# A change to a kernel

A Trainium2 kernel in raw Bass. Each change is traced through the code before it is run; then its result is given, and at the end why.

## The inputs

From the reference program:

~~~python
D_MODEL = 2048
BATCH = 1
SEQ = 128
DEPTH = 2
DEC_BATCH = 1
DEC_SEQ = 256
PAST_LEN = 128
GRID_W = 64
HEAD_DIM = 64
ATTN_W = D_MODEL // 2
N_HEADS = ATTN_W // HEAD_DIM
N_KV_HEADS = 4
GQA_GROUP = N_HEADS // N_KV_HEADS
KV_W = N_KV_HEADS * HEAD_DIM
POOL_W = D_MODEL // 4
POOL_WINDOWS = (2, 4, 8, 16)
POOL_GROUPS = len(POOL_WINDOWS)
POOL_GW = POOL_W // POOL_GROUPS
CONV_W = D_MODEL // 4
CONV_K = 31
MIX_W = ATTN_W + POOL_W + CONV_W
IN_W = ATTN_W + 2 * KV_W + POOL_W + 2 * CONV_W
WINDOW = 128
BLOCK = 128
D_FF = 4 * D_MODEL
ROPE_BASE = 10000.0
EPS = 1e-6
NEG = -1e30
kernel_name = 'hybrid_pool_swa_conformer_flow_step'
_drawn_inputs = setup_inputs
def setup_inputs(seed: int = 0) -> dict:
    key = jax.random.key(seed)
    ks = jax.random.split(key, 24)
    def nrm(k, shape, scale):
        return jax.random.normal(k, shape, jnp.float32) * scale
    return {
        'x_prompt': nrm(ks[0], (BATCH, SEQ, D_MODEL), 1.0),
        'x_sample': nrm(ks[1], (DEC_BATCH, DEC_SEQ, D_MODEL), 1.0),
        'cache_k': nrm(ks[2], (DEC_BATCH, DEPTH, PAST_LEN, N_KV_HEADS, HEAD_DIM), 1.0),
        'cache_v': nrm(ks[3], (DEC_BATCH, DEPTH, PAST_LEN, N_KV_HEADS, HEAD_DIM), 1.0),
        'c': nrm(ks[4], (DEC_BATCH, D_MODEL), 1.0),
        'c_ctx': nrm(ks[5], (D_MODEL,), 1.0),
        'w_ada': nrm(ks[6], (DEPTH, D_MODEL, 6 * D_MODEL), D_MODEL ** -0.5),
        'b_ada': nrm(ks[7], (DEPTH, 6 * D_MODEL), 0.02),
        'g_pre1': 1.0 + nrm(ks[8], (DEPTH, D_MODEL), 0.02),
        'g_post1': 1.0 + nrm(ks[9], (DEPTH, D_MODEL), 0.02),
        'g_pre2': 1.0 + nrm(ks[10], (DEPTH, D_MODEL), 0.02),
        'g_post2': 1.0 + nrm(ks[11], (DEPTH, D_MODEL), 0.02),
        'w_in': nrm(ks[12], (DEPTH, D_MODEL, IN_W), D_MODEL ** -0.5),
        'sink': nrm(ks[13], (DEPTH, N_HEADS), 0.5),
        'w_pool': nrm(ks[14], (DEPTH, POOL_GROUPS, POOL_GW, POOL_GW), POOL_GW ** -0.5),
        'pool_scale': 1.0 + nrm(ks[15], (DEPTH, POOL_W), 0.1),
        'conv_dw': nrm(ks[16], (DEPTH, CONV_K, CONV_W), CONV_K ** -0.5),
        'conv_b': nrm(ks[17], (DEPTH, CONV_W), 0.02),
        'conv_ln_g': 1.0 + nrm(ks[18], (DEPTH, CONV_W), 0.02),
        'conv_ln_b': nrm(ks[19], (DEPTH, CONV_W), 0.02),
        'w_conv_pw': nrm(ks[20], (DEPTH, CONV_W, CONV_W), CONV_W ** -0.5),
        'w_out': nrm(ks[21], (DEPTH, MIX_W, D_MODEL), MIX_W ** -0.5),
        'w_mlp1': nrm(ks[22], (DEPTH, D_MODEL, D_FF), D_MODEL ** -0.5),
        'w_mlp2': nrm(ks[23], (DEPTH, D_FF, D_MODEL), D_FF ** -0.5),
    }
def setup_inputs(seed=0):
    import zlib
    import numpy as np
    out = dict(_drawn_inputs(seed))
    spreads = {}
    factors = {'g_pre1': 2.946,
     'g_post1': 4.326,
     'g_pre2': 4.622,
     'g_post2': 4.843,
     'sink': 64.0,
     'conv_b': 7.116,
     'conv_ln_g': 8.0,
     'conv_ln_b': 8.0,
     'cache_k': 8.0,
     'cache_v': 8.0}
    for name, (base, spread) in spreads.items():
        noise = np.random.default_rng([zlib.crc32(name.encode()), seed]).standard_normal(out[name].shape)
        drawn = base * np.exp(spread * noise) if base else spread * noise
        out[name] = __import__('jax').numpy.asarray(drawn.astype(out[name].dtype))
    for name, factor in factors.items():
        out[name] = (out[name] * factor).astype(out[name].dtype)
    return out
~~~

## The kernel

This version passes the check below. Parts that the changes do not touch are left out, as marked.

~~~python
from contextlib import ExitStack
import concourse.bass as bass
from concourse import mybir
F32 = mybir.dt.float32
F32R = mybir.dt.float32r
ALU = mybir.AluOpType
ACT = mybir.ActivationFunctionType
AX_X = mybir.AxisListType.X
P = 128
D = 2048
DEPTH = 2
CTX, LAT = 128, 256
TOK = CTX + LAT
GROUPS = ((0, 0, CTX), (1, CTX, TOK))
DT = D // P
# ... lines 16 to 18 left out
TAPS = 31
CONV_UNITS = 26
# ... lines 21 to 26 left out
CHUNK = 8
CHUNKS = D_FF // P // CHUNK
NC = 512
TT = TOK // P
Q_IN, Q_OUT, Q_MLP = 0, 12, 20
Q_CHUNK = 8
Q_LAYER = Q_MLP + CHUNKS * Q_CHUNK
B_IN, B_MLP = 0, 12
# ... lines 35 to 49 left out
WIDE_BLOCKS = ({0: ((0, 20, 1), (1, 0, 2), (1, 1, 2)), 4: ((1, 8, 3), (1, 9, 3), (1, 10, 3))},
               {0: ((1, 20, 1),), 4: ()})
def half_of_quad(layer, lo, blocks=3):
    return {k: 2 * s + h for s in range(min(blocks, len(WIDE_BLOCKS[layer][lo]))) for h, k in enumerate(WIDE_QUADS[s])}
def blocks_of_chunk(layer, lo, blocks=3):
    return min(blocks, len(WIDE_BLOCKS[layer][lo]))
def turn_quad(layer, lo, blocks=3):
    n = blocks_of_chunk(layer, lo, blocks)
    return WIDE_TURNS[n - 1] if n else None
def turns_before(layer, lo, i):
    return i + (TURNS + layer * (LATE_TURNS + 1) + lo)
def wide_before(layer, lo, i, slot):
    return i * len(WIDE_BLOCKS[layer][lo]) + (ADA_WIDE * layer + 3 * lo * (1 - layer) + slot)
# ... lines 63 to 69 left out
BANK_ACC, BANK_ADA = 4, 7
# ... lines 71 to 78 left out
LAT_BANKS = ((0, 1), (2, 7), (4, 5), (6, 3))
# ... lines 80 to 84 left out
STEPS = [(pair, what) for pair in range(HEADS // 2) for what in range(3)]
LAST = len(STEPS)
AHEAD = 4
ADA_STEPS = 3 * (ADA_BLOCKS - ADA_MIX) // 2
ROW_CHUNKS = (256, 384, 512, 896)
def taps_at(u):
    done = [min(4 * TAPS, -(-4 * TAPS * max(v, 0) // CONV_UNITS)) for v in (u, u + 1)]
# ... lines 92 to 98 left out
        self.engine, self.sem, self.n = engine, sem, 0
# ... lines 100 to 107 left out
def backbone(nc, x_prompt, x_sample, cache_k, cache_v, c, c_ctx, w_ada, b_ada, g_pre1, g_post1, g_pre2,
# ... lines 109 to 111 left out
    with ctx:
# ... lines 113 to 130 left out
        h_hi = new("h_hi", [DT, TOK], F32R)
        h_lo = new("h_lo", [DT, TOK], F32R)
# ... lines 133 to 137 left out
        full = new("full", [DT, TOK])
        hid_hi = at("hid_hi", [CHUNK, TOK], F32R, t_at)
        hid_lo = at("hid_lo", [CHUNK, TOK], F32R, t_at + 4 * CHUNK * TOK)
# ... lines 141 to 179 left out
        rot = at("rot", [4, LAT], F32, t_off(prob_n))
        ck = at("ck", [256], F32, t_off(prob_n + 4 * LAT))
        k_out = at("k_out", [256], F32, t_off(prob_n + 4 * LAT + 256))
        cos_t = at("cos_t", [LAT], F32, t_off(2 * prob_n))
        sin_t = at("sin_t", [LAT], F32, t_off(2 * prob_n + LAT))
# ... lines 185 to 188 left out
        rot2 = at("rot2", [4, LAT], F32, t_off(o_pw))
# ... lines 190 to 220 left out
        ps = ctx.enter_context(nc.psum_tensor("ps", [P, 8, 512], F32))
        gate_rows = nc.dram_tensor("gate_rows", [2 * DEPTH, 2, D], F32).ap()
        def sems(names):
            return [sem(n) for n in names.split()]
        raw_landed = [sem(f"raw_landed{s}") for s in range(SLOTS)]
        ada_landed = [sem(f"ada_landed{s}") for s in range(SLOTS)]
        aside_landed = [sem(f"aside_landed{s}") for s in range(SLOTS)]
        hi_ready, lo_ready, unit_used, acc_free = sems("hi_ready lo_ready unit_used acc_free")
        acc_done, acc_added, side_done, side_free = sems("acc_done acc_added side_done side_free")
        f_done, f_added, f_squared, gates_turned, gates_copied, rows_stored, gates_landed, gate_done, coefs_ready = sems(
            "f_done f_added f_squared gates_turned gates_copied rows_stored gates_landed gate_done coefs_ready")
# ... lines 232 to 237 stand in the diff
        rows_landed, sinks_landed, consts_ready = sems("rows_landed sinks_landed consts_ready")
        prompt_landed, sample_landed = sems("prompt_landed sample_landed")
        rows_turned, cond_raw, cond_sig, cond_ready, x_turned, x_copied = sems(
            "rows_turned cond_raw cond_sig cond_ready x_turned x_copied")
        x_updated, full_ready, h_hi_ready, h_ready = sems("x_updated full_ready h_hi_ready h_ready")
        conv_w_landed, pads_ready, sig_ready, conv_ready, ln_sum, cen_ready, csq_ready, csq_used = sems(
            "conv_w_landed pads_ready sig_ready conv_ready ln_sum cen_ready csq_ready csq_used")
        glu_ready, edge_landed = sems("glu_ready edge_landed")
        masks_ready = sem("masks_ready")
        lnv_ready, lnstd_ready, ln_ready, silu_sig, conv_act, pw_ready, pw_hi, pw_done = sems(
            "lnv_ready lnstd_ready ln_ready silu_sig conv_act pw_ready pw_hi pw_done")
        pool_summed, pooled, pool_mm, pool_hi, pool_done = sems("pool_summed pooled pool_mm pool_hi pool_done")
        rope_landed, cachev_landed, kv_turned, v_ready, ck_turned, ck_taken, kd_ready, kv_out = sems(
            "rope_landed cachev_landed kv_turned v_ready ck_turned ck_taken kd_ready kv_out")
        s_ready, nb_ready, s_read, p_ready, rden_ready, pn_ready, t_ready, pt_ready, o_ready, o_taken, o_hi, o_done = sems(
            "s_ready nb_ready s_read p_ready rden_ready pn_ready t_ready pt_ready o_ready o_taken o_hi o_done")
        relu_ready, sqh_ready, hidh_ready, hid_ready, facc_zero = sems("relu_ready sqh_ready hidh_ready hid_ready facc_zero")
        y_stored, c_landed, c_turned = sems("y_stored c_landed c_turned")
        dve_chain, pool_chain = sems("dve_chain pool_chain")
        def quad(layer, phase):
            return layer * Q_LAYER + phase
        def blk(layer, phase):
            return layer * B_LAYER + phase
        def per_token(t, n, lo=0, hi=TOK):
            return t[:, lo:hi].unsqueeze(1).to_broadcast([P, n, hi - lo])
        def wide(w, j):
            return w[:, j % 4, :, :].rearrange("p a b -> p (a b)").rearrange("p (k n) -> p k n", k=2)
        def tokens(t):
            return slice(P * t, P * t + P)
        def ctx_turned(p, g):
            return 8 * (p - 1) + g + 1
# ... lines 269 to 277 stand in the diff
            def load_unit(j, q, src, skew=0):
                sp.wait_ge(lo_ready, 4 * q + (j - 3 + skew))
                sp.dma_start(raw[:, j % 4, :, :], src).then_inc(raw_landed[j % 4], 16)
            def load_wide(j, q, w, layer, row, col, wait=True):
                if wait:
# ... lines 283 to 290 left out
            def load_ada_late(b, j):
                sp.wait_ge(ada_used, wide_before(0, 4, 3, 2) * 8 + (4 * (ADA_BLOCKS + b) + j - 3))
                src = w_ada[1, 1024 * b + 2 * P * j:1024 * b + 2 * P * j + 2 * P, LATE_BLOCK * NC:LATE_BLOCK * NC + NC]
                sp.dma_start(wide(ada_raw, j), src.rearrange("(k p) n -> p k n", p=P)).then_inc(ada_landed[j], 16)
            def load_ada_wide(layer, lo, i, b, j):
                sp.wait_ge(ada_used, wide_before(layer, lo, i, 0) * 8 + (4 * (ADA_BLOCKS + b) + j - 3))
                of, begin, step = WIDE_BLOCKS[layer][lo][b // 2]
                src = w_ada[of, 1024 * (b % 2) + 2 * P * j:1024 * (b % 2) + 2 * P * j + 2 * P, bass.ds(i * (step * NC) + begin * NC, NC)]
# ... lines 299 to 301 left out
            def load_blocks(layer, w, q, col, ada, first_ada=False):
                for j in range(8):
                    load_unit(j, q, part(w, layer, 512 * (j % 4), col + UC * (j // 4)))
                    if ada is not None and j >= 4:
                        load_ada(0, ada, 0, j % 4)
                    elif ada is not None and not first_ada:
                        load_ada(0, ada - 2, 1, j)
# ... lines 309 to 399 left out
        def _(pool):
# ... lines 401 to 410 left out
            def ctx_lows(p):
                for g in range(4):
                    kts = slice(4 * g, 4 * g + 4)
# ... lines 414 to 417 left out
                    nc.gpsimd.tensor_tensor(h_lo[:, kts, tokens(0)], full[:, kts, tokens(0)], h_hi[:, kts, tokens(0)].bitcast(F32),
                                            ALU.subtract).then_inc(ctx_lo, 1)
            for layer in range(DEPTH):
                if layer == 0:
                    pool.wait_ge(h_ready, 8)
                else:
                    ctx_lows(2 * layer)
                    pool.wait_ge(ctx_lo, 4 * 2 * layer)
                    pool.wait_ge(norm_lo, 4 * 2 * layer)
# ... lines 427 to 443 left out
                pool.wait_ge(acc_free, blk(layer, 6))
# ... lines 445 to 470 left out
                done = layer * LAST
                def normalise(s):
                    n, k = (TOK if STEPS[s][1] else CTX), s % 2
                    pool.wait_ge(rden_ready, done + s + 1)
                    nc.gpsimd.tensor_tensor(prob[:, k, :, 0:n], prob[:, k, :, 0:n], rden[:, k, :].unsqueeze(2).to_broadcast([P, 2, n]),
                                            ALU.mult).then_inc(pn_ready, 1)
                def out_low(s):
                    pair, what = STEPS[s]
                    pool.wait_ge(o_hi, done + s + 1)
                    nc.gpsimd.tensor_tensor(h_lo[:, pair, tokens(what)], o_sb[:, s % 2, :], h_hi[:, pair, tokens(what)].bitcast(F32),
                                            ALU.subtract).then_inc(o_done, 1)
# ... lines 482 to 487 left out
                pool.wait_ge(ctx_lo, 4 * (2 * layer + 1))
                pool.wait_ge(norm_lo, 4 * (2 * layer + 1))
# ... lines 490 to 492 left out
        def _(act):
            def w_high(j, q, to=None):
                act.wait_ge(raw_landed[j % 4], 16 * (q + (j // 4 + 1)))
                dst = w_hi if to is None else to
                nc.scalar.activation(dst[:, j % 4, :, :], raw[:, j % 4, :, :], ACT.Copy).then_inc(hi_ready, 1)
# ... lines 498 to 526 left out
            def copy_out(pair, tile):
                nc.scalar.activation(z[:, bass.ds(tile, 2), :], ps[:, 2 * pair:2 * pair + 2, 0:TOK], ACT.Copy).then_inc(acc_free, 1)
            def two_out(tile):
                return {3: lambda: copy_out(0, tile), 7: lambda: copy_out(1, tile + 2)}
            def h_high(i):
                act.wait_ge(full_ready, i + 1)
                nc.scalar.activation(h_hi[:, 2 * i:2 * i + 2, :], full[:, 2 * i:2 * i + 2, :], ACT.Copy).then_inc(h_hi_ready, 1)
# ... lines 534 to 552 left out
            def modulate(kt, a, b, src, layer, k, shift):
                return nc.scalar.activation(full[:, kt, a:b], src, ACT.Identity, scale=coef[:, k, kt, a // P > 0:(a // P > 0) + 1],
                                            bias=mods[:, layer, shift + kt, a // P > 0:(a // P > 0) + 1])
            def modulate_ctx(p, g, *how):
                act.wait_ge(xt_ready, ctx_turned(p, g))
                for i in range(4):
                    last = modulate(4 * g + i, 0, CTX, ps[:, CTX_BANKS[g], P * i:P * i + P], *how)
                last.then_inc(full_act, 1)
            def modulate_lat(p, g, *how):
                act.wait_ge(xt_ready, lat_turned(p, g))
# ... lines 563 to 568 stand in the diff
            def high_lat(p, g):
                act.wait_ge(full_act, lat_full(p, g))
                act.wait_ge(full_dve, lat_full(p, g))
                nc.scalar.activation(h_hi[:, 4 * g:4 * g + 4, CTX:TOK], full[:, 4 * g:4 * g + 4, CTX:TOK], ACT.Copy).then_inc(norm_hi, 1)
            def close_stage(r, q, layer, k, shift):
                p, how = r + 1, (layer, k, shift)
# ... lines 575 to 581 left out
                square_x(r, 1)
                square_f(r, 3, 2)
                root_x(p, 1)
                root_f(r, 2)
                act.wait_ge(coefs_ready, 2 * r + 2)
                modulate_ctx(p, 0, *how)
# ... lines 588 to 596 stand in the diff
                act.wait_ge(unit_used, 4 * q + 4)
                w_high(3, q + 1)
                high_ctx(p, 2)
                modulate_lat(p, 2, *how)
                high_lat(p, 2)
                high_ctx(p, 3)
                modulate_lat(p, 3, *how)
                high_lat(p, 3)
# ... lines 605 to 622 left out
            for g in range(12):
                b, j = divmod(g, 4)
                act.wait_ge(x_turned, g + 1)
                nc.scalar.activation(full[:, 4 * j:4 * j + 4, P * b:P * b + P],
                                     ps[:, X_BANKS[g % 2], :].rearrange("p (t n) -> p t n", n=P), ACT.Copy).then_inc(x_copied, 1)
# ... lines 628 to 632 left out
            for layer in range(DEPTH):
# ... lines 634 to 641 left out
                else:
                    with act.Fori(0, 2) as i:
                        eight_units(quad(layer, Q_IN) + i * 2, two_out(i * 4 + CA0))
                act.wait_ge(acc_free, blk(layer, 4))
                nc.scalar.activation(z[:, CG0:CG0 + 4, :], z[:, CG0:CG0 + 4, :], ACT.Sigmoid).then_inc(sig_ready, 1)
                for k, tile in enumerate((PU0, K0, Q0)):
                    eight_units(quad(layer, Q_IN + 4) + k * 2, two_out(tile))
# ... lines 649 to 670 left out
                nc.scalar.activation(vt[:, 2, :], ps[:, 5, 0:256], ACT.Copy).then_inc(v_ready, 1)
                nc.scalar.activation(k_out[:, :], ps[:, 5, 256:512], ACT.Copy).then_inc(v_ready, 1)
                store_gates(2 * layer)
                for t in range(4):
                    act.wait_ge(pw_ready, 4 * layer + t + 1)
                    nc.scalar.activation(h_hi[:, 12 + t, :], ps[:, t, 0:TOK], ACT.Copy).then_inc(pw_hi, 1)
                done = layer * LAST
                def exps(s):
                    pair, what = STEPS[s]
                    n, k = (TOK if what else CTX), s % 2
                    act.wait_ge(nb_ready, done + s + 1)
                    if done + s >= 2:
                        act.wait_ge(t_ready, done + s - 1)
# ... lines 684 to 688 left out
                def out_high(s):
                    pair, what = STEPS[s]
                    act.wait_ge(o_taken, done + s + 1)
                    nc.scalar.activation(h_hi[:, pair, tokens(what)], o_sb[:, s % 2, :], ACT.Copy).then_inc(o_hi, 1)
                def side_copy(n, t):
                    if t < 2:
                        act.wait_ge(side_done, 8 * layer + 2 * n + t + 1)
                    else:
                        act.wait_ge(unit_used, 4 * (quad(layer, Q_OUT) + n) + 4)
# ... lines 698 to 700 left out
                    nc.scalar.activation(dst, ps[:, BANK_ACC + t, :], ACT.Copy).then_inc(side_free, 1)
# ... lines 702 to 723 left out
                def relu_out(pair, tile, ch, b):
                    hidden = ch * 4 + b
                    nc.scalar.activation(z[:, 16:18, :], ps[:, 2 * pair:2 * pair + 2, 0:TOK], ACT.Relu).then_inc(acc_free, 1)
                    act.wait_ge(acc_free, blk(layer, B_MLP + 1) + ch * B_CHUNK + b)
                    act.wait_ge(hid_ready, hidden + (32 * layer + 1))
                    nc.scalar.activation(z[:, 18:20, :], z[:, 16:18, :], ACT.Square).then_inc(sqh_ready, 1)
                    act.wait_ge(sqh_ready, hidden + (32 * layer + 1))
                    nc.scalar.activation(hid_hi[:, bass.ds(tile, 2), :], z[:, 18:20, :], ACT.Copy).then_inc(hidh_ready, 1)
# ... lines 732 to 745 left out
                act.wait_ge(hid_ready, 32 * (layer + 1) + 1)
# ... lines 747 to 754 left out
        def _(dve):
            chain = Chain(dve, dve_chain)
            nc.vector.memset(rden[:, 0, 1:2], 0.0).then_inc(hid_ready, 1)
            for i in range(TT):
                nc.vector.memset(row_sum[:, i // 2, i % 2:i % 2 + 1], 0.0).then_inc(acc_added, 1)
            def w_low(j, q, spare=False, skew=0):
                high, low = (e_hi, e_lo) if spare else (w_hi, w_lo)
                dve.wait_ge(hi_ready, 4 * q + (j + 1 + skew))
                nc.vector.tensor_tensor(low[:, j % 4, :, :], raw[:, j % 4, :, :], high[:, j % 4, :, :].bitcast(F32),
                                        ALU.subtract).then_inc(lo_ready, 1)
# ... lines 765 to 780 left out
            def products(block, b, j, mark0, turned, turns, slot):
                n, k0 = block * 2 + (ADA_BLOCKS + b), mark0 + 3 * (4 * b + j)
                begin = b % 2 == 0 and j == 0
# ... lines 784 to 815 left out
            def chunk_mods(layer, lo, i, n):
                for slot in range(n):
                    of, begin, step = WIDE_BLOCKS[layer][lo][slot]
                    block_mods(turns_before(layer, lo, i), n, slot, of, i * (4 * step) + 4 * begin)
            def eight_units(q, before=None, after=None, prefetch=8):
                for j in range(8):
# ... lines 822 to 825 left out
                    for f in (after or {}).get(j, ()):
# ... lines 827 to 865 left out
            def modulate(kt, a, b, src, layer, k, shift):
                return nc.vector.tensor_scalar(full[:, kt, a:b], src, coef[:, k, kt, a // P > 0:(a // P > 0) + 1],
                                               mods[:, layer, shift + kt, a // P > 0:(a // P > 0) + 1], ALU.mult, ALU.add)
            def modulate_ctx(p, g, *how):
                dve.wait_ge(xt_ready, ctx_turned(p, g))
                for i in range(4):
                    last = modulate(4 * g + i, 0, CTX, ps[:, CTX_BANKS[g], P * i:P * i + P], *how)
                last.then_inc(full_dve, 1)
            def modulate_lat(p, g, *how):
                dve.wait_ge(xt_ready, lat_turned(p, g))
# ... lines 876 to 881 stand in the diff
                nc.vector.tensor_tensor(h_lo[:, kts, CTX:TOK], full[:, kts, CTX:TOK], h_hi[:, kts, CTX:TOK].bitcast(F32),
                                        ALU.subtract).then_inc(norm_lo, 1)
            def last_quad(r, n):
                return quad(r // 2, Q_OUT + 4 if r % 2 == 0 else Q_MLP + (CHUNKS - 1) * Q_CHUNK + 4) + n
            def close_stage(r, before, layer, k, shift, q):
                p, how = r + 1, (layer, k, shift)
# ... lines 888 to 894 left out
                    sum_squares_x(r, t - 1)
                    sum_squares_f(r, t)
                    norm_x(p, t - 1)
                    update_x(r, t)
                dve.wait_ge(coefs_ready, 2 * r + 2)
# ... lines 900 to 908 stand in the diff
                for g in (2, 3):
                    modulate_lat(p, g, *how)
                    low_lat(p, g)
            def turned_gates(r, bank, col):
                dve.wait_ge(gates_turned, r + 1)
# ... lines 914 to 947 left out
            def rows_mods(n):
                tile = DT * (n % 2) + 4 * (n // 2)
                dve.wait_ge(ada_turned, 2 * n + 2)
                for b in range(2):
                    kts = slice(tile + 2 * b, tile + 2 * b + 2)
                    nc.vector.tensor_tensor(mods[:, 0, kts, :],
                                            ps[:, ADA_FIRST[n % 2], 4 * b:4 * b + 4].rearrange("p (t g) -> p t g", g=2),
                                            pb[:, 0, kts].unsqueeze(2).to_broadcast([P, 2, 2]), ALU.add).then_inc(mods_ready, 1)
            def first_rows(c):
                quad_kts = slice(4 * c, 4 * c + 4)
# ... lines 958 to 970 left out
                for i in (2 * c, 2 * c + 1):
                    kts = slice(2 * i, 2 * i + 2)
# ... lines 973 to 975 left out
                    nc.vector.tensor_tensor(h_lo[:, kts, :], full[:, kts, :], h_hi[:, kts, :].bitcast(F32),
                                            ALU.subtract).then_inc(h_ready, 1)
# ... lines 978 to 982 left out
            for layer in range(DEPTH):
# ... lines 984 to 1015 left out
                for i in range(3):
                    after = {j: [lambda c=c: tap(c) for c in taps_at(8 * i + j)] for j in range(8)}
# ... lines 1018 to 1027 left out
                def center():
                    dve.wait_ge(ln_sum, layer + 1)
                    chain.link(nc.vector.tensor_scalar(rstd[:, :], ps[:, BANK_SUM, 0:TOK], 1.0 / 512, None, ALU.mult))
                    nc.vector.tensor_tensor(act_in[:, :, :], conv[:, :, :], per_token(rstd, 4), ALU.subtract).then_inc(cen_ready, 1)
# ... lines 1032 to 1052 left out
                def pool_low():
                    for g in range(4):
                        dve.wait_ge(pool_hi, 4 * layer + g + 1)
                        nc.vector.scalar_tensor_tensor(out=h_lo[:, 8 + g, :], in0=ps[:, g, 0:TOK],
                                                       scalar=pa[:, layer, POOL_S + g:POOL_S + g + 1],
                                                       in1=h_hi[:, 8 + g, :].bitcast(F32), op0=ALU.mult, op1=ALU.subtract).then_inc(pool_done, 1)
# ... lines 1059 to 1081 left out
                after = {j: [lambda c=c: tap(c) for c in taps_at(24 + j)] for j in range(8)}
# ... lines 1083 to 1090 left out
                for t in range(4):
                    dve.wait_ge(pw_hi, 4 * layer + t + 1)
                    nc.vector.tensor_tensor(h_lo[:, 12 + t, :], ps[:, t, 0:TOK], h_hi[:, 12 + t, :].bitcast(F32), ALU.subtract).then_inc(pw_done, 1)
                dve.wait_ge(masks_ready, 2 * (layer + 1))
                done = layer * LAST
                def stats(s):
                    pair, what = STEPS[s]
                    k = s % 2
                    dve.wait_ge(s_ready, done + s + 1)
# ... lines 1100 to 1106 left out
                    nc.vector.tensor_tensor(sink_in[:, k, :], nbias[:, k, :], nsinks[:, layer, 2 * pair:2 * pair + 2], ALU.subtract).then_inc(nb_ready, 1)
                def denominator(s):
                    k = s % 2
                    dve.wait_ge(p_ready, done + s + 1)
                    chain.link(nc.vector.tensor_tensor(row_sum[:, k, :], row_sum[:, k, :], sink_e[:, k, :], ALU.add))
                    nc.vector.reciprocal(rden[:, k, :], row_sum[:, k, :]).then_inc(rden_ready, 1)
                def turned_out(s):
                    pair, what = STEPS[s]
                    dve.wait_ge(t_ready, done + s + 1)
# ... lines 1116 to 1120 left out
                def take_out(s):
                    dve.wait_ge(o_ready, done + s + 1)
                    if done + s >= 2:
                        dve.wait_ge(o_done, done + s - 1)
# ... lines 1125 to 1170 left out
                def hidden_low(tile, n):
                    dve.wait_ge(hidh_ready, n + 1)
                    nc.vector.tensor_tensor(hid_lo[:, bass.ds(tile, 2), :], z[:, 18:20, :], hid_hi[:, bass.ds(tile, 2), :].bitcast(F32),
                                            ALU.subtract).then_inc(hid_ready, 1)
                def ada_products(lo, i, b, j, mark0):
                    products(wide_before(layer, lo, i, 0), b, j, mark0, flipped, turns_before(layer, lo, i), b // 2)
                def add_acc(ch, n, t):
# ... lines 1178 to 1180 left out
                    if t < 2:
                        dve.wait_ge(acc_done, ch * 8 + (56 * layer + 2 * n + t + 1))
                    else:
                        dve.wait_ge(unit_used, ch * (4 * Q_CHUNK) + 4 * quad(layer, Q_MLP + 4 + n) + 4)
                    dve.wait_ge(acc_added, i + 3)
                    dst = facc[:, place(n), t, :]
                    nc.vector.tensor_tensor(dst, dst, ps[:, BANK_ACC + t, :], ALU.add).then_inc(acc_added, 1)
                last_layer = layer == DEPTH - 1
                def mlp_quad(lo, i, k, mark0, adds=None, blocks=3):
                    ch, halves = i + lo, half_of_quad(layer, lo, blocks)
                    with_products = k + 1 in halves
                    late = with_products and k >= 4
                    for j in range(4):
                        if k == 3 and j == 3:
                            hidden_low(2 * k, ch * 4 + (k + 32 * layer))
                        tail = blocks < 3 and k == 6 and not last_layer
                        if tail and j == 3:
                            early_units(ch * Q_CHUNK + quad(layer, Q_MLP + k + 2))
# ... lines 1199 to 1202 left out
                        w_low(j, ch * Q_CHUNK + quad(layer, Q_MLP + k + 1), blocks < 3 and k == 6 and j < 3,
                              TAIL_SKEW if tail and j == 3 else 0)
                        if k < 3 and j == 3:
                            hidden_low(2 * k, ch * 4 + (k + 32 * layer))
                        if with_products and not (late and j == 2):
                            ada_products(lo, i, halves[k + 1], j, mark0)
                        if k == turn_quad(layer, lo, blocks) and j == 3:
                            chunk_mods(layer, lo, i, blocks_of_chunk(layer, lo, blocks))
                r, ch = 2 * layer + 1, CHUNKS - 1
                for lo, hi in PARTS:
                    n0, marks_each = chain.n, 12 * len(half_of_quad(layer, lo))
                    with dve.Fori(0, hi - lo) as i:
                        for k in range(Q_CHUNK):
# ... lines 1216 to 1219 left out
                    chain.n = n0 + (hi - lo) * marks_each
# ... lines 1221 to 1227 left out
                for k in range(4):
                    mlp_quad(lo, ch - lo, k, n1, None, 2)
                    if k == 0:
                        turned_gates(r, BANK_ADA, 0)
                dve.wait_ge(acc_added, 84 * (layer + 1) + 3)
                for n in range(3):
# ... lines 1234 to 1236 left out
                    mlp_quad(lo, ch - lo, 4 + n, n1, add_n, 2)
# ... lines 1238 to 1240 left out
                if not last_layer:
                    close_stage(r, other_chunks, layer + 1, 0, SH1, quad(layer + 1, 0))
                else:
                    for t in range(TT):
                        add_f(r, 3, t, other_chunks)
                        gate_f(r, 3, t)
                        sum_squares_f(r, t)
                        update_x(r, t)
# ... lines 1249 to 1257 stand in the diff
                                                    start=begin and k == 0 and i == 0, stop=end and k == 3 and i == 2)
                last.then_inc(unit_used, 1)
            def unit_tok(j, q, kt, hi, lo, t, begin, end, bank=BANK_ACC, spare=False):
                high, low = (e_hi, e_lo) if spare else (w_hi, w_lo)
                for k in range(2):
                    for i, (v, w) in enumerate(((hi, high), (lo, high), (hi, low))):
                        last = nc.tensor.matmul(ps[:, bank + t, :], v[:, kt + k, tokens(t)], wide(w, j)[:, k, :],
                                                start=begin and k == 0 and i == 0, stop=end and k == 1 and i == 2)
                return last
            def unit_all(j, q, kt, hi, lo, free, done, bank=BANK_ACC):
                pe.wait_ge(lo_ready, 4 * q + (j + 1))
                for t in range(TT):
                    if j == 0:
                        free(t)
                    last = unit_tok(j, q, kt, hi, lo, t, j == 0, j == 3, bank)
                    if done and j == 3 and t < 2:
                        last.then_inc(done, 1)
                last.then_inc(unit_used, 1)
# ... lines 1276 to 1279 left out
            def close_stage(r, q, kt0, hi, lo, free, beside=None, before=None, begun=0):
                for n in range(3):
                    for j in range(0 if n else begun, 4):
                        if before:
                            before(n, j)
                        unit_all(j, q + n, kt0 + 2 * j, hi, lo, (lambda t, n=n: free(n, t)), f_done, F_BANKS[n])
                        if beside:
                            beside(n, j)
                for t in range(TT):
                    free(3, t)
                    for j in range(4):
                        if t == 0:
                            pe.wait_ge(lo_ready, 4 * (q + 3) + (j + 1) + (TAIL_SKEW if j == 3 and r < 2 * DEPTH - 1 else 0))
                        last = unit_tok(j, q + 3, kt0 + 2 * j, hi, lo, t, j == 0, j == 3, F_BANKS[3], j < 3)
# ... lines 1294 to 1296 left out
                        last.then_inc(f_done, 1)
            def keep_warm(n, bank):
                for i in range(n):
                    nc.tensor.matmul(ps[:, bank, P:2 * P], ident[:, :], cond_all[:, 0:P], start=True, stop=True)
            def turn_block(t, kt, bank, col):
                return nc.tensor.matmul(ps[:, bank, col:col + P], x[:, t, P * kt:P * kt + P], diag[:, t, :], start=True, stop=True)
            def turn_lat(t, g):
                for i in range(4):
                    last = turn_block(t, 4 * g + i, LAT_BANKS[g][i // 2], LAT * (i % 2) + P * (t - 1))
                return last
            def turn_x(p):
                pe.wait_ge(xn_ready, 3 * (p - 1) + 1)
                for g in range(4):
                    for i in range(4):
                        last = turn_block(0, 4 * g + i, CTX_BANKS[g], P * i)
                    last.then_inc(xt_ready, 1)
                pe.wait_ge(mods_ready, (TURNS, TURNS + ADA_WIDE - 1, TURNS + ADA_WIDE)[p - 1])
                pe.wait_ge(gates_copied, p)
                pe.wait_ge(xn_ready, 3 * (p - 1) + 2)
                turn_lat(1, 0)
                turn_lat(1, 1)
                keep_warm(FILL, LAT_BANKS[0][0])
# ... lines 1319 to 1330 stand in the diff
                batch = 0 if w < BATCHES[1][0] else 1
                first, n = BATCHES[batch]
                begin, end = w == first and v == 0, w == first + n - 1 and v == 3
                for u in (2 * v, 2 * v + 1):
                    pe.wait_ge(ada_landed[u % 4], 16 * (2 * w + u // 4 + 1 - ADA_ASIDE))
                if begin:
# ... lines 1337 to 1340 left out
                for u in (2 * v, 2 * v + 1):
                    for k in range(2):
                        g = 2 * (u % 2) + k
                        last = nc.tensor.matmul(ps[32 * g:32 * g + 32, BANK_ADA, :], cond_at(2 * u + k, w - first),
                                                wide(ada_raw, u)[:, k, :], start=begin, stop=end)
# ... lines 1346 to 1372 left out
            def turn_sums(blocks, n):
                pe.wait_ge(sums_folded, blocks + n)
                pe.wait_ge(mods_ready, blocks + TURNS)
                moving = cond[:, :, 2:2 + 2 * n].rearrange("p (t r) m -> p r t m", r=4)
                for r in range(4):
# ... lines 1378 to 1390 stand in the diff
                        after[j]()
            pe.wait_ge(consts_ready, 3)
            pe.wait_ge(c_landed, 32)
            nc.tensor.transpose(ps[:, BANK_SUM, 0:2 * DT], c_rows[0:2 * DT, :], ident[0:2 * DT, 0:2 * DT]).then_inc(c_turned, 1)
            pe.wait_ge(cond_ready, 1)
# ... lines 1396 to 1401 left out
            def turn_first_x(g):
                b, j = divmod(g, 4)
# ... lines 1404 to 1409 left out
            def unit_rows(u, part):
# ... lines 1411 to 1413 left out
                for k, t in ((part // 2, 2 * (part % 2)), (part // 2, 2 * (part % 2) + 1)):
                    for i, (w, v) in enumerate(((w_hi, h_hi), (w_hi, h_lo), (w_lo, h_hi))):
# ... lines 1416 to 1436 left out
            for u in range(PAIRS - 2, PAIRS):
                for part in range(4):
                    unit_rows(u, part)
            for layer in range(DEPTH):
                first = layer == 0
# ... lines 1442 to 1449 stand in the diff
                else:
                    two_blocks(quad(layer, Q_IN + 4), blk(layer, B_IN + 4), after={1: lambda: turn_sums(wide_before(0, 4, 3, 2), 1)})
                    with pe.Fori(1, 3) as i:
                        two_blocks(quad(layer, Q_IN + 4) + i * 2, blk(layer, B_IN + 4) + i * 2)
                def ln_sums():
# ... lines 1455 to 1467 left out
                two_blocks(quad(layer, Q_IN + 10), blk(layer, B_IN + 10), ADA_QKV // 2 + 3 if first else None,
                           after={2: turn_then_sums, 4: ln_squares})
# ... lines 1470 to 1478 left out
                for g in range(4):
                    pe.wait_ge(acc_free, blk(layer, B_MLP) - (1 if g < 2 else 0))
# ... lines 1481 to 1493 left out
                done = layer * LAST
                def scores(s):
                    pair, what = STEPS[s]
                    a, b = (TOK - LAT, 512) if what else (0, CTX)
                    if s:
                        pe.wait_ge(s_read, done + s)
                    for e in range(2):
                        half = slice(64 * e, 64 * e + 64)
                        last = nc.tensor.matmul(ps[:, e, 0:b - a], z[half, pair, P * what:P * what + P],
                                                kd[half, pair // 2, a:b], start=True, stop=True)
                    last.then_inc(s_ready, 1)
                def turn(s):
                    pair, what = STEPS[s]
                    pe.wait_ge(pn_ready, done + s + 1)
                    if done + s >= 1:
                        pe.wait_ge(pt_ready, done + s)
                    if done + s >= 2:
                        pe.wait_ge(o_taken, done + s - 1)
# ... lines 1512 to 1516 left out
                def mix(s):
                    pair, what = STEPS[s]
                    kv = pair // 2
                    blocks = (1, 2, 3) if what else (0,)
                    pe.wait_ge(pt_ready, done + min(s + 2, LAST))
                    if done + s >= 1:
                        pe.wait_ge(o_taken, done + s)
# ... lines 1524 to 1528 left out
                def side_piece(c):
# ... lines 1530 to 1535 left out
                    last = unit_tok(j, q, 8 + 2 * j, h_hi, h_lo, t, j == 0, j == 3)
# ... lines 1537 to 1540 left out
                def out_piece(c):
                    j, t = divmod(c - 48, TT)
                    q = quad(layer, Q_OUT + 4)
                    if t == 0:
                        pe.wait_ge(lo_ready, 4 * q + (j + 1))
                        pe.wait_ge(o_done, done + 6 * (j + 1))
                    if j == 0:
                        pe.wait_ge(side_free, 12 * layer + 9 + t + 1)
                    last = unit_tok(j, q, 2 * j, h_hi, h_lo, t, j == 0, False)
# ... lines 1550 to 1553 left out
                def step(i):
# ... lines 1555 to 1557 left out
                    ada = first and i < ADA_STEPS
                    if i < LAST:
                        scores(i)
                        any_piece(2 * i + AHEAD)
                        if ada:
# ... lines 1563 to 1567 left out
                    if i < LAST + 2:
# ... lines 1569 to 1571 left out
                        if ada and what == 0:
# ... lines 1573 to 1585 left out
                    step(i)
                def out_before(n, j):
                    if n == 0:
                        pe.wait_ge(o_done, done + LAST)
                def out_taken(n, t):
                    if n > 1:
# ... lines 1592 to 1622 stand in the diff
                    if k == 0:
                        pe.wait_ge(mods_ready, TURNS + (wide_before(0, 4, 3, 0) if layer == 0 else ADA_WIDE + 4))
                        turn_gates(r, 3, BANK_ADA, 0)
                    if k == 1:
                        pe.wait_ge(gates_copied, r + 1)
                def last_hidden(n, j):
                    if n == 0:
                        pe.wait_ge(hid_ready, 32 * (layer + 1) - 3 + j + 1)
                def last_taken(n, t):
                    if n == 0:
                        pe.wait_ge(acc_added, 84 * (layer + 1) + t + 1)
                    elif n > 1:
                        pe.wait_ge(f_added, 12 * r + 3 * (n - 2) + t + 1)
                def last_beside(n, j):
                    if 4 + n == turn_quad(layer, lo, 2) and j == 2:
                        turn_sums(wide_before(layer, lo, ch - lo, 0), blocks_of_chunk(layer, lo, 2))
                close_stage(r, quad(layer, Q_MLP) + ch * Q_CHUNK + 4, 0, hid_hi, hid_lo, last_taken, last_beside, last_hidden)
# ... lines 1640 to 1644 left out
_OUTS = [(1, CTX, D), (1, LAT, D), (1, DEPTH, CTX, KV_HEADS, HD), (1, DEPTH, CTX, KV_HEADS, HD)]
def shape_tables():
# ... lines 1647 to 1649 left out
    token = np.arange(LAT)
    pos = np.stack([token // grid_w, token % grid_w]).astype(np.float32)
    cos, sin = np.empty((P, LAT), np.float32), np.empty((P, LAT), np.float32)
# ... lines 1653 to 1657 left out
    for g, w in enumerate(POOL_WINDOWS):
        for s, length in enumerate((CTX, LAT)):
# ... lines 1660 to 1679 left out
~~~

## The check

Each version is built for the chip and then run in the instruction-level simulator with its race detector on. The run must end, and the outputs must be finite and agree with the reference within bounds. A version can fail by a data race, a semaphore race, a deadlock, NaN or inf, wrong values, a read of memory that it has not written, or a refusal by the build. The simulator fills memory that was never written with NaN and refuses most reads of bytes that still belong to an earlier tile.

## Change 1, to the kernel above

~~~diff
--- before.py
+++ after.py
@@ -232,6 +232,7 @@
         sum_f_ready, std_f_ready, x_squared, sum_x_ready, std_x_ready, xn_ready = sems(
             "sum_f_ready std_f_ready x_squared sum_x_ready std_x_ready xn_ready")
         xt_ready, full_act, full_dve, norm_hi, norm_lo, ctx_hi, ctx_lo = sems("xt_ready full_act full_dve norm_hi norm_lo ctx_hi ctx_lo")
+        first_full, first_hi, first_lo = sems("first_full first_hi first_lo")
         x0_squared, x0_var, x0_std, x0_ready = sems("x0_squared x0_var x0_std x0_ready")
         ada_used, ada_copied, ada_turned, mods_ready, sums_flipped, sums_folded = sems(
             "ada_used ada_copied ada_turned mods_ready sums_flipped sums_folded")
@@ -269,9 +270,9 @@
         def lat_turned(p, g):
             return 8 * (p - 1) + 4 + g + 1
         def ctx_full(p, g):
-            return 6 * (p - 1) + g // 2 + 1
+            return 6 * (p - 1) + (1 if g < 2 else 3)
         def lat_full(p, g):
-            return 6 * (p - 1) + 2 + g + 1
+            return 6 * (p - 1) + (3 + g if g else 2)
         block = ctx.enter_context(nc.Block())
         @block.sync
         def _(sp):
@@ -563,6 +564,15 @@
                 for i in range(2):
                     last = modulate(4 * g + i, CTX, TOK, ps[:, LAT_BANKS[g][0], LAT * i:LAT * i + LAT], *how)
                 last.then_inc(full_act, 1)
+            def first_lat(p, *how):
+                act.wait_ge(xt_ready, lat_turned(p, 0))
+                modulate(0, CTX, TOK, ps[:, LAT_BANKS[0][0], 0:LAT], *how).then_inc(first_full, 1)
+                act.wait_ge(first_full, 2 * p)
+                nc.scalar.activation(h_hi[:, 0:2, CTX:TOK], full[:, 0:2, CTX:TOK], ACT.Copy).then_inc(first_hi, 1)
+                modulate(2, CTX, TOK, ps[:, LAT_BANKS[0][1], 0:LAT], *how).then_inc(full_act, 1)
+                act.wait_ge(full_act, lat_full(p, 0))
+                act.wait_ge(full_dve, lat_full(p, 0))
+                nc.scalar.activation(h_hi[:, 2:4, CTX:TOK], full[:, 2:4, CTX:TOK], ACT.Copy).then_inc(norm_hi, 1)
             def high_ctx(p, g):
                 act.wait_ge(full_dve if g % 2 else full_act, ctx_full(p, g))
                 nc.scalar.activation(h_hi[:, 4 * g:4 * g + 4, 0:CTX], full[:, 4 * g:4 * g + 4, 0:CTX], ACT.Copy).then_inc(ctx_hi, 1)
@@ -588,9 +598,8 @@
                 square_x(r, 2)
                 high_ctx(p, 0)
                 root_x(p, 2)
+                first_lat(p, *how)
                 modulate_ctx(p, 2, *how)
-                modulate_lat(p, 0, *how)
-                high_lat(p, 0)
                 high_ctx(p, 1)
                 modulate_lat(p, 1, *how)
                 high_lat(p, 1)
@@ -876,6 +885,14 @@
                 for i in range(2):
                     last = modulate(4 * g + 2 + i, CTX, TOK, ps[:, LAT_BANKS[g][1], LAT * i:LAT * i + LAT], *how)
                 last.then_inc(full_dve, 1)
+            def first_lat(p, *how):
+                dve.wait_ge(xt_ready, lat_turned(p, 0))
+                modulate(1, CTX, TOK, ps[:, LAT_BANKS[0][0], LAT:2 * LAT], *how).then_inc(first_full, 1)
+                modulate(3, CTX, TOK, ps[:, LAT_BANKS[0][1], LAT:2 * LAT], *how).then_inc(full_dve, 1)
+                for kts, ready, count, done in ((slice(0, 2), first_hi, p, first_lo), (slice(2, 4), norm_hi, 4 * p - 3, norm_lo)):
+                    dve.wait_ge(ready, count)
+                    nc.vector.tensor_tensor(h_lo[:, kts, CTX:TOK], full[:, kts, CTX:TOK], h_hi[:, kts, CTX:TOK].bitcast(F32),
+                                            ALU.subtract).then_inc(done, 1)
             def low_lat(p, g):
                 dve.wait_ge(norm_hi, 4 * (p - 1) + g + 1)
                 kts = slice(4 * g, 4 * g + 4)
@@ -900,9 +917,8 @@
                 modulate_ctx(p, 1, *how)
                 sum_squares_x(r, 2)
                 norm_x(p, 2)
+                first_lat(p, *how)
                 modulate_ctx(p, 3, *how)
-                modulate_lat(p, 0, *how)
-                low_lat(p, 0)
                 modulate_lat(p, 1, *how)
                 low_lat(p, 1)
                 w_low(3, q)
@@ -1249,9 +1265,11 @@
                     dve.wait_ge(x_updated, 36)
         @block.tensor
         def _(pe):
-            def unit(j, q, pair, kt, hi, lo, begin, end):
+            def unit(j, q, pair, kt, hi, lo, begin, end, second_half=None):
                 pe.wait_ge(lo_ready, 4 * q + (j + 1))
                 for k in range(4):
+                    if k == 2 and second_half:
+                        second_half()
                     for t in range(2):
                         for i, (w, v) in enumerate(((w_hi, hi), (w_hi, lo), (w_lo, hi))):
                             last = nc.tensor.matmul(ps[:, 2 * pair + t, 0:TOK], w[:, j % 4, k, P * t:P * t + P], v[:, kt + k, :],
@@ -1319,12 +1337,19 @@
                 pe.wait_ge(xn_ready, 3 * (p - 1) + 3)
                 turn_lat(2, 0).then_inc(xt_ready, 1)
                 turn_lat(2, 1).then_inc(xt_ready, 1)
+            def turn_rest(p):
                 for g in (2, 3):
                     pe.wait_ge(full_act, ctx_full(p, 2 * g - 4))
                     pe.wait_ge(full_dve, ctx_full(p, 2 * g - 3))
                     turn_lat(1, g)
                     turn_lat(2, g).then_inc(xt_ready, 1)
             def h_wait(p, j):
+                if j == 0:
+                    pe.wait_ge(ctx_lo, 4 * (p - 1) + 1)
+                    pe.wait_ge(full_act, lat_full(p, 0))
+                    pe.wait_ge(full_dve, lat_full(p, 0))
+                    pe.wait_ge(first_lo, p)
+                    return
                 pe.wait_ge(ctx_lo, 4 * (p - 1) + j + 1)
                 pe.wait_ge(norm_lo, 4 * (p - 1) + j + 1)
             def ada_pair(w, v):
@@ -1378,13 +1403,13 @@
                     last = nc.tensor.matmul(ps[32 * r:32 * r + 32, BANK_ADA, MOD:MOD + 8 * n], fold[:, :], moving[:, r, :, :],
                                             start=True, stop=True)
                 last.then_inc(ada_turned, 1)
-            def two_blocks(q, b, ada=None, ready=None, after=None):
+            def two_blocks(q, b, ada=None, ready=None, after=None, second_half=None):
                 for j in range(8):
                     if j % 4 == 0 and not (isinstance(b, int) and b + j // 4 <= 1):
                         pe.wait_ge(acc_free, b + (j // 4 - 1))
                     if ready and j < 4:
                         ready(j)
-                    unit(j, q, j // 4, 4 * (j % 4), h_hi, h_lo, j % 4 == 0, j % 4 == 3)
+                    unit(j, q, j // 4, 4 * (j % 4), h_hi, h_lo, j % 4 == 0, j % 4 == 3, second_half if j == 0 else None)
                     if ada is not None and j % 2:
                         ada_pair(ada, j // 2)
                     if after and j in after:
@@ -1442,8 +1467,9 @@
                 if first:
                     two_blocks(2, 2, ADA_CU // 2)
                 else:
-                    with pe.Fori(0, 2) as i:
-                        two_blocks(quad(layer, Q_IN) + i * 2, blk(layer, B_IN) + i * 2, None, lambda j: h_wait(2 * layer, j))
+                    two_blocks(quad(layer, Q_IN), blk(layer, B_IN), None, lambda j: h_wait(2 * layer, j),
+                               {0: lambda: turn_rest(2 * layer)}, lambda: pe.wait_ge(norm_lo, 4 * (2 * layer - 1) + 1))
+                    two_blocks(quad(layer, Q_IN + 2), blk(layer, B_IN + 2))
                 if first:
                     for i in range(3):
                         two_blocks(Q_IN + 4 + 2 * i, B_IN + 4 + 2 * i, ADA_QKV // 2 + i)
@@ -1592,31 +1618,37 @@
                         pe.wait_ge(f_added, 24 * layer + 3 * (n - 2) + t + 1)
                 close_stage(2 * layer, quad(layer, Q_OUT + 4), 0, h_hi, h_lo, out_taken, before=out_before, begun=3)
                 turn_x(2 * layer + 1)
-                def mlp_up(lo, i, k, blocks=3):
+                def mlp_up(lo, i, k, blocks=3, opening=False):
                     ch = i + lo
                     q, b = ch * Q_CHUNK + quad(layer, Q_MLP + k), ch * B_CHUNK + blk(layer, B_MLP)
                     for j in range(4):
                         if j == 0:
                             pe.wait_ge(acc_free, b + (k - 1))
-                        if k == 0:
+                        if opening:
                             h_wait(2 * layer + 1, j)
-                        unit(j, q, k % 2, 4 * j, h_hi, h_lo, j == 0, j == 3)
+                        unit(j, q, k % 2, 4 * j, h_hi, h_lo, j == 0, j == 3,
+                             (lambda: pe.wait_ge(norm_lo, 4 * (2 * layer) + 1)) if opening and j == 0 else None)
+                        if opening and j == 0:
+                            turn_rest(2 * layer + 1)
                         if k == turn_quad(layer, lo, blocks) and j == 2:
                             turn_sums(wide_before(layer, lo, i, 0), blocks_of_chunk(layer, lo, blocks))
+                def mlp_chunk(lo, i, opening=False):
+                    ch = i + lo
+                    for k in range(4):
+                        mlp_up(lo, i, k, opening=opening and k == 0)
+                    for n in range(4):
+                        q, k = ch * Q_CHUNK + quad(layer, Q_MLP + 4 + n), 4 + n
+                        for j in range(4):
+                            if n == 0:
+                                pe.wait_ge(hid_ready, ch * 4 + (32 * layer + 1 + j + 1))
+                            unit_all(j, q, 2 * j, hid_hi, hid_lo,
+                                     lambda t: pe.wait_ge(acc_added, ch * 12 + (84 * layer + 3 * n + t + 1)), acc_done)
+                            if k == turn_quad(layer, lo) and j == 2:
+                                turn_sums(wide_before(layer, lo, i, 0), blocks_of_chunk(layer, lo))
+                mlp_chunk(0, 0, True)
                 for lo, hi in PARTS:
-                    with pe.Fori(0, hi - lo) as i:
-                        ch = i + lo
-                        for k in range(4):
-                            mlp_up(lo, i, k)
-                        for n in range(4):
-                            q, k = ch * Q_CHUNK + quad(layer, Q_MLP + 4 + n), 4 + n
-                            for j in range(4):
-                                if n == 0:
-                                    pe.wait_ge(hid_ready, ch * 4 + (32 * layer + 1 + j + 1))
-                                unit_all(j, q, 2 * j, hid_hi, hid_lo,
-                                         lambda t: pe.wait_ge(acc_added, ch * 12 + (84 * layer + 3 * n + t + 1)), acc_done)
-                                if k == turn_quad(layer, lo) and j == 2:
-                                    turn_sums(wide_before(layer, lo, i, 0), blocks_of_chunk(layer, lo))
+                    with pe.Fori(0 if lo else 1, hi - lo) as i:
+                        mlp_chunk(lo, i)
                 ch, r = CHUNKS - 1, 2 * layer + 1
                 for k in range(4):
                     mlp_up(lo, ch - lo, k, 2)
~~~

### Trace

1. Hunks in order.
- Semaphores: new `first_full`, `first_hi`, `first_lo`.
- `ctx_full`, `lat_full`: new counts on `full_act`/`full_dve`.
- ACT `first_lat`: reads banks `LAT_BANKS[0]` = (0, 1), writes `full` tiles 0 and 2, `h_hi` tiles 0:2 and 2:4, latent columns.
- ACT `close_stage`: `first_lat` before `modulate_ctx(p, 2)`; `modulate_lat(p, 0)` and `high_lat(p, 0)` removed.
- DVE `first_lat`: reads banks 0 and 1, writes `full` tiles 1 and 3, `h_lo` 0:2 and 2:4.
- DVE `close_stage`: `first_lat` before `modulate_ctx(p, 3)`; `modulate_lat(p, 0)` and `low_lat(p, 0)` removed.
- PE `unit`: hook `second_half` at k == 2.
- PE `turn_x` split; groups 2 and 3 move to `turn_rest`; `h_wait` gets a j == 0 form.
- `two_blocks` passes the hook; layer 1's `Fori(0, 2)` becomes two calls, the second without `h_wait`.
- `mlp_up`/`mlp_chunk`: chunk 0 peeled, loop starts at 1 when lo is 0.

2. Counts on `full_act` and `full_dve`. New order per stage on ACT: ctx 0 (1), `first_lat` (2), ctx 2 (3), lat 1, 2, 3 (4, 5, 6). On DVE: ctx 1 (1), `first_lat` (2), ctx 3 (3), lat 1, 2, 3 (4, 5, 6). `ctx_full` gives 1, 1, 3, 3 and `lat_full` gives 2, 4, 5, 6, plus 6(p−1). For p = 1, 2, 3 the bases are 0, 6, 12, with six increments a stage on each. The table matches the order.

3. Other counts. `first_hi` and `first_lo` get one increment a stage from one engine; the waits are `p`. `norm_hi` still gets four a stage; DVE waits `4 * p - 3` = 1, 5, 9, the value `low_lat(p, 0)` used. `norm_lo` gets four a stage; the hooks wait `4 * (2 * layer) + 1` = 1 (p = 1), 9 (p = 3) and `4 * (2 * layer - 1) + 1` = 5 (p = 2), each the increment after tiles 2:4. `first_full` gets one increment from ACT and one from DVE a stage. Can `act.wait_ge(first_full, 2 * p)` be met by other increments? ACT has made p of its own at that point. DVE's increment for stage p+1 sits behind `dve.wait_ge(first_hi, p)`, which ACT raises only after this wait. So 2p means both writes of stage p, and the wait has one meaning.

4. What banks 0 and 1 hold. `turn_lat(t, 0)` writes tile i to `LAT_BANKS[0][i // 2]` at column `LAT * (i % 2) + P * (t - 1)`. Bank 0: tile 0 in columns 0:256, tile 1 in 256:512. Bank 1: tiles 2 and 3 likewise. The new reads take tile 0 from bank 0 `0:LAT`, tile 1 from bank 0 `LAT:2 * LAT`, tile 2 from bank 1 `0:LAT`, tile 3 from bank 1 `LAT:2 * LAT`. The indices are right, and `xt_ready` at `lat_turned(p, 0)` = 5, 13, 21 follows `turn_lat(2, 0)`, so TensorE has finished both banks.

5. Who reads which bank. Before the change, ACT's `modulate_lat` read only `LAT_BANKS[g][0]` and DVE's only `LAT_BANKS[g][1]`: one engine to a bank. Does anything keep the engines apart now? At p = 1:
- ACT: `act.wait_ge(xt_ready, 5)`, then the activation reading `ps[:, 0, 0:256]`.
- DVE: `dve.wait_ge(xt_ready, 5)`, then `tensor_scalar` reading `ps[:, 0, 256:512]`.
Both are released by the same increment and both cover all 128 partitions. No wait by either engine on the other stands before these reads: `first_full` is waited on only after ACT's read, and DVE never waits on it. Earlier handshakes (`root_x(p, 2)`, `norm_x(p, 2)`) precede both reads and bring the engines to the wait at about the same time; they order neither read after the other.

6. Is read against read on disjoint columns allowed? The Trainium skill, PSUM — Partial Sum Buffer, states that two different engines on one bank and quadrant at once raise the collision error, a ScalarE read with a VectorE read included, whether they touch the same bytes or disjoint columns, and that guarding goes by bank, not address. The two reads of bank 0 are such a pair, unordered in each of the three stages.

7. Bank 1. DVE's read of `ps[:, 1, 256:512]` follows its bank 0 read and increments `full_dve`. ACT's read of `ps[:, 1, 0:256]` follows `wait_ge(first_full, 2 * p)`, which covers only DVE's bank 0 instruction. `act.wait_ge(full_dve, lat_full(p, 0))` comes after ACT's read, too late to separate them. This is a second unordered pair; the `h_hi` copy in between makes the overlap narrower but orders nothing.

8. SBUF side of `first_lat`. The copy of `full[:, 0:2]` waits for `first_full` = 2p, covering tile 0 (own engine) and tile 1. The copy of `full[:, 2:4]` waits on `full_act` and `full_dve` at 2. DVE's subtractions wait on `first_hi` and `norm_hi`, which follow those copies and so the writes of `full`. These close.

9. First unit on PE. It writes banks 0 and 1 (`2 * pair + t`, pair 0). `h_wait(p, 0)` waits for `full_act` and `full_dve` at `lat_full(p, 0)`, the last PSUM reads of `first_lat` on each engine, and `first_lo` covers the bank 0 reads through `first_hi`. k = 0, 1 read tiles 0, 1 under `first_lo` and `ctx_lo`; k = 2, 3 read tiles 2, 3 under the `norm_lo` hook. The group 1 context low is needed first at j = 1, where `ctx_lo` is waited at +2.

10. `turn_rest` inside the open group. It runs after unit 0 with `start=True` into banks (4, 5) and (6, 3); the open accumulation is in banks 0 and 1, so its bits are untouched. Its waits are `full_act`/`full_dve` at 1 for g = 2 and at 3 for g = 3. `CTX_BANKS` is left out, so its overlap with these banks is not judged. Unit 4 writes banks 2 and 3 after `norm_lo` at 4(p−1)+4, which follows the reads of groups 1 and 3.

11. Deadlock? ACT's `wait_ge(unit_used, 4 * q + 4)` precedes `modulate_lat(p, 2)`; unit 0 needs only `first_lat` and context lows, both raised before it. `modulate_ctx(p, 2)` and `(p, 3)` need `xt_ready` 3 and 4, raised in `turn_x`. `xt_ready` 7 and 8 come after unit 0 and are needed for units 2 and 3. Whether `w_low(3, q)` stands before them as needed rests on the `q` passed in lines left out. The printed lines show no cycle.

12. Peeled loops. The second `two_blocks` and later chunks drop `h_wait`; those waits were already met by PE earlier in the stage. `Fori(1, hi - lo)` with chunk 0 peeled keeps the same chunk set and counts.

13. Weighing. Counts, indices and SBUF ordering close. The fault is the ScalarE and VectorE reads of bank 0, released by one `xt_ready` increment with no order between them, then the same on bank 1. The lack of ordering holds on every schedule and is met at p = 1, the close of the first output stage. The `first_full` wait is unambiguous and ranks below it. The forecast is a PSUM bank conflict reported as a data race.

Verdict before the run: it fails with a data race (chance of passing: 24 in 100).

### Result

The version failed with a data race.

~~~text
PsumBankConflict: PSUM bank conflict (core 0): Activation READ(ps) and the earlier DVE READ(ps) both use PSUM bank 0, partitions 0-31, and nothing orders them: the earlier instruction is DVE instruction #625 and engine Activation is only synchronized with DVE instructions through #624.
Prior Instruction I-6718 : DVE TensorScalarPtr wait:S[xt_ready]>=5 out=[dt.float32@full_55_set+512:[[6144, 128], [1, 256]]] in=[dt.float32@ps_set+256:[[4096, 128], [1, 256]], dt.float32@coef_79_set+67:[[128, 128], [1, 1]], dt.float32@mods_70_set+99:[[384, 128], [1, 1]]] op0=AluOpType.mult reverse0=False op1=AluOpType.add reverse1=False apply_transpose=False is_tensor_scalar_addr=False is_scalar_tensor_tensor=False is_tensor_tensor_scan=False negate_second_output=False  update:S[first_full]++1
Current Instruction I-4074 : ACT Activation wait:S[xt_ready]>=5 out=[dt.float32@full_55_set+128:[[6144, 128], [1, 256]]] in=[dt.float32@ps_set:[[4096, 128], [1, 256]], dt.float32@mods_70_set+97:[[384, 128], [1, 1]], dt.float32@coef_79_set+65:[[128, 128], [1, 1]], 0] func=ActivationFunctionType.Identity  update:S[first_full]++1
~~~

## Trying a fix

Steps 5 to 7 found it: Activation I-4074 reads tile 0 and DVE #625 (I-6718) tile 1 of bank 0, both released by `xt_ready` 5; the clock reaches only #624. Swapping tiles 1 and 2 between the banks gives each engine one bank, keeping tiles 0 and 1 first.

~~~diff
--- before.py
+++ after.py
@@ -570,5 +570,5 @@
                 act.wait_ge(first_full, 2 * p)
                 nc.scalar.activation(h_hi[:, 0:2, CTX:TOK], full[:, 0:2, CTX:TOK], ACT.Copy).then_inc(first_hi, 1)
-                modulate(2, CTX, TOK, ps[:, LAT_BANKS[0][1], 0:LAT], *how).then_inc(full_act, 1)
+                modulate(2, CTX, TOK, ps[:, LAT_BANKS[0][0], LAT:2 * LAT], *how).then_inc(full_act, 1)
                 act.wait_ge(full_act, lat_full(p, 0))
                 act.wait_ge(full_dve, lat_full(p, 0))
@@ -888,5 +888,5 @@
             def first_lat(p, *how):
                 dve.wait_ge(xt_ready, lat_turned(p, 0))
-                modulate(1, CTX, TOK, ps[:, LAT_BANKS[0][0], LAT:2 * LAT], *how).then_inc(first_full, 1)
+                modulate(1, CTX, TOK, ps[:, LAT_BANKS[0][1], 0:LAT], *how).then_inc(first_full, 1)
                 modulate(3, CTX, TOK, ps[:, LAT_BANKS[0][1], LAT:2 * LAT], *how).then_inc(full_dve, 1)
                 for kts, ready, count, done in ((slice(0, 2), first_hi, p, first_lo), (slice(2, 4), norm_hi, 4 * p - 3, norm_lo)):
@@ -1321,5 +1321,6 @@
             def turn_lat(t, g):
                 for i in range(4):
-                    last = turn_block(t, 4 * g + i, LAT_BANKS[g][i // 2], LAT * (i % 2) + P * (t - 1))
+                    side, col = (i // 2, i % 2) if g else (i % 2, i // 2)
+                    last = turn_block(t, 4 * g + i, LAT_BANKS[g][side], LAT * col + P * (t - 1))
                 return last
             def turn_x(p):
~~~

Group 0 now lies as tiles 0 and 2 in bank 0, read by ACT alone, and tiles 1 and 3 in bank 1, read by DVE alone, so neither pair remains. Waits and counts stay. `keep_warm` still touches only columns P to 2P of bank 0, which `turn_lat(2, 0)` rewrites. The remaining risk is a fault in the peeled chunk or in `turn_rest` that the first stop hid, since `CTX_BANKS` is left out. Chance of passing: 82 in 100.

The patched version passed the check.

The pass confirms one reader per bank in `first_lat`: ScalarE on bank 0, VectorE on bank 1. It was a simulator run, not one on a chip. The patch cures the fault, adds no wait and gives up nothing of the change: tiles 0 and 1 still come first. The three edits were tested only together. The doubt about `turn_rest` rested on the left-out `CTX_BANKS`; no further fault showed.

## Why change 1 failed

The deciding rule is in the Trainium skill, PSUM — Partial Sum Buffer: two engines must not use one bank and quadrant at once, even when both read and the columns are disjoint. In the original `modulate_lat`, the bank index `[0]` for ScalarE and `[1]` for VectorE kept them apart. A chip would be harmed when the reads overlap in time: that page reports a collision error and mostly wrong read data (not run for this kernel).

The trace in hindsight. Steps 5 and 6 decided it. Step 11 is false in "unit 0 needs only `first_lat` and context lows": it also waits on `lo_ready` at `4 * q + 1`, with `q` the quad of that unit, and on `acc_free`. Step 7's pair on bank 1 is unordered in the code but not reported, and the patched version lacks it, since ScalarE no longer reads bank 1 in `first_lat`. Steps 10 and 11 rested on left-out lines (`CTX_BANKS`, the `q` passed), as did step 5's remark on `root_x` and `norm_x`. The patched version keeps `turn_rest` and those waits, which settles the doubts of steps 10 and 11 for the simulator only.

To carry over. When reads of a PSUM result are redistributed between ScalarE and VectorE, list the bank of each read and check that any two by different engines on one bank and quadrant are ordered by a semaphore wait, directly or through another engine. The same holds where one of the two accesses is a write. A shared wait on the producer, or disjoint columns, does not separate them.
